# Down-projection phase: one weight unit per group multiplied directly in fp32 rather than as a hi/lo split, with semaphore bookkeeping, ring release, PE loop form and pick start adjusted

A Trainium2 kernel in raw Bass, reviewed for correctness before it was run.

## The reference

~~~python
import jax, jax.numpy as jnp
from jax import lax
import numpy as np
D_MODEL = 2048
BATCH = 1
SEQ = 256
DEPTH = 1
D_MIX = D_MODEL
D_CONF = D_MIX // 2
D_SC = D_MIX - D_CONF
CONF_KERNEL = 31
SC_KERNEL = 3
D_IN_PROJ = 2 * D_CONF + 3 * D_SC
PEER_HEADS = 8
N_KEYS = 128
N_EXPERTS = N_KEYS * N_KEYS
D_KEY = 256
D_HALF = D_KEY // 2
TOPK_HALF = 16
TOPK = 16
TOKEN_BLOCK = 128
LN_EPS = 1e-5
DEEPNORM_ALPHA = (2.0 * DEPTH) ** 0.25
DEEPNORM_BETA = (8.0 * DEPTH) ** -0.25
kernel_name = 'hybrid_conformer_shortconv_peer_layer'
def layer_norm(x, g, b):
    xf = x.astype(jnp.float32)
    mu = jnp.mean(xf, axis=-1, keepdims=True)
    var = jnp.mean(jnp.square(xf - mu), axis=-1, keepdims=True)
    y = (xf - mu) * lax.rsqrt(var + LN_EPS) * g.astype(jnp.float32) + b.astype(jnp.float32)
    return y.astype(x.dtype)
def causal_depthwise_conv(x, w, b):
    k, c = w.shape
    y = lax.conv_general_dilated(
        x, w[:, None, :].astype(x.dtype), window_strides=(1,), padding=[(k - 1, 0)],
        dimension_numbers=('NWC', 'WIO', 'NWC'), feature_group_count=c)
    return y + b
def peer_block(x_tok, w_q, sub_keys, peer_u, peer_v):
    t = x_tok.shape[0]
    q = (x_tok @ w_q).reshape(t, PEER_HEADS, 2, D_HALF)
    s = jnp.einsum('thpc,hpnc->thpn', q, sub_keys).astype(jnp.float32)
    s1, i1 = lax.top_k(s[:, :, 0], TOPK_HALF)
    s2, i2 = lax.top_k(s[:, :, 1], TOPK_HALF)
    cand = (s1[..., :, None] + s2[..., None, :]).reshape(t, PEER_HEADS, TOPK_HALF * TOPK_HALF)
    top_s, ci = lax.top_k(cand, TOPK)
    e1 = jnp.take_along_axis(i1, ci // TOPK_HALF, axis=-1)
    e2 = jnp.take_along_axis(i2, ci % TOPK_HALF, axis=-1)
    experts = e1 * N_KEYS + e2
    g = jax.nn.softmax(top_s, axis=-1)
    u_sel = peer_u[experts]
    act = jax.nn.gelu(jnp.einsum('td,thkd->thk', x_tok, u_sel), approximate=False)
    coef = act * g.astype(act.dtype)
    v_sel = peer_v[experts]
    return jnp.einsum('thk,thkd->td', coef, v_sel)
def setup_inputs(seed: int = 0) -> dict:
    key = jax.random.key(seed)
    ks = jax.random.split(key, 20)
    f32 = jnp.float32
    L = DEPTH
    def nrm(k, shape, scale):
        return jax.random.normal(k, shape, f32) * scale
    return {
        'x': jax.random.normal(ks[0], (BATCH, SEQ, D_MODEL), f32),
        'w_in': nrm(ks[1], (L, D_MODEL, D_IN_PROJ), D_MODEL ** -0.5),
        'b_in': nrm(ks[2], (L, D_IN_PROJ), 0.02),
        'conf_conv_w': nrm(ks[3], (L, CONF_KERNEL, D_CONF), CONF_KERNEL ** -0.5),
        'conf_conv_b': nrm(ks[4], (L, D_CONF), 0.02),
        'conf_ln_g': 1.0 + nrm(ks[5], (L, D_CONF), 0.02),
        'conf_ln_b': nrm(ks[6], (L, D_CONF), 0.02),
        'sc_conv_w': nrm(ks[7], (L, SC_KERNEL, D_SC), SC_KERNEL ** -0.5),
        'sc_conv_b': nrm(ks[8], (L, D_SC), 0.02),
        'w_out': nrm(ks[9], (L, D_MIX, D_MODEL), D_MIX ** -0.5 * DEEPNORM_BETA),
        'b_out': nrm(ks[10], (L, D_MODEL), 0.02),
        'ln1_g': 1.0 + nrm(ks[11], (L, D_MODEL), 0.02),
        'ln1_b': nrm(ks[12], (L, D_MODEL), 0.02),
        'w_q': nrm(ks[13], (L, D_MODEL, PEER_HEADS * D_KEY), D_MODEL ** -0.5),
        'sub_keys': nrm(ks[14], (L, PEER_HEADS, 2, N_KEYS, D_HALF), D_HALF ** -0.5),
        'peer_u': nrm(ks[15], (L, N_EXPERTS, D_MODEL), D_MODEL ** -0.5),
        'peer_v': nrm(ks[16], (L, N_EXPERTS, D_MODEL), DEEPNORM_BETA),
        'ln2_g': 1.0 + nrm(ks[17], (L, D_MODEL), 0.02),
        'ln2_b': nrm(ks[18], (L, D_MODEL), 0.02),
    }
def reference(x, w_in, b_in, conf_conv_w, conf_conv_b, conf_ln_g, conf_ln_b,
              sc_conv_w, sc_conv_b, w_out, b_out, ln1_g, ln1_b,
              w_q, sub_keys, peer_u, peer_v, ln2_g, ln2_b):
    splits = [D_CONF, 2 * D_CONF, 2 * D_CONF + D_SC, 2 * D_CONF + 2 * D_SC]
    for l in range(DEPTH):
        h = x @ w_in[l] + b_in[l]
        a_val, a_gate, sc_b, sc_c, sc_h = jnp.split(h, splits, axis=-1)
        a = a_val * jax.nn.sigmoid(a_gate)
        a = causal_depthwise_conv(a, conf_conv_w[l], conf_conv_b[l])
        a = jax.nn.silu(layer_norm(a, conf_ln_g[l], conf_ln_b[l]))
        s = sc_b * causal_depthwise_conv(sc_c * sc_h, sc_conv_w[l], sc_conv_b[l])
        y = jnp.concatenate([a, s], axis=-1) @ w_out[l] + b_out[l]
        x = layer_norm(DEEPNORM_ALPHA * x + y, ln1_g[l], ln1_b[l])
        x_blocks = x.reshape(-1, TOKEN_BLOCK, D_MODEL)
        wq_l, sk_l, u_l, v_l = w_q[l], sub_keys[l], peer_u[l], peer_v[l]
        f = lax.map(lambda xb: peer_block(xb, wq_l, sk_l, u_l, v_l), x_blocks)
        f = f.reshape(x.shape)
        x = layer_norm(DEEPNORM_ALPHA * x + f, ln2_g[l], ln2_b[l])
    return x
_drawn_inputs = setup_inputs
def setup_inputs(seed=0):
    import zlib
    import numpy as np
    out = dict(_drawn_inputs(seed))
    spreads = {}
    factors = {'conf_ln_g': 2.901, 'conf_ln_b': 3.508, 'sc_conv_b': 2.734, 'ln2_g': 2.826, 'ln2_b': 2.842}
    for name, (base, spread) in spreads.items():
        noise = np.random.default_rng([zlib.crc32(name.encode()), seed]).standard_normal(out[name].shape)
        drawn = base * np.exp(spread * noise) if base else spread * noise
        out[name] = __import__('jax').numpy.asarray(drawn.astype(out[name].dtype))
    for name, factor in factors.items():
        out[name] = (out[name] * factor).astype(out[name].dtype)
    return out
~~~

## The kernel before

This version passed the check below.

Parts that the change does not touch are left out, as marked.

~~~python
import concourse.bass as bass
from concourse import mybir
from contextlib import ExitStack
P = 128
T = 256
TB = T // P
D = 2048
KT = D // P
HALF = KT // 2
CONF_TILES = 8
SC_TILES = 8
TAPS = 31
SC_TAPS = 3
HEADS = 8
TOPK = 16
N_KEYS = 128
DCH = 512
NCH = D // DCH
GROUP = 4
GROUPS = N_KEYS // GROUP
BATCH = 8
INNER = 2
OUTER = BATCH // INNER
JOINED = 2
JCOLS = JOINED * DCH
NB = T // BATCH
PICKS = HEADS * TOPK
ROWS = 4
PICKS_IN = 8
PART_OF_TILE = 2
DUMP_ENDS = [16, 32, 48, 64, 80, 96, 112, 120, 124, 126, N_KEYS]
DUMPS = len(DUMP_ENDS)
PARTS = 2
LOWER = 2.0 ** 11
EXPONENT = 0x7F800000
FRACTION = 0x007FFFFF
ONE = 0x3F800000
ALPHA = 2.0 ** 0.25
EPS = 1e-5
RAW = 4
SPLIT = 4
LEAD = 3
HLEAD = LEAD + 1
U_CONF = 0
U_SC = U_CONF + 2 * 2 * CONF_TILES
U_OUT = U_SC + 3 * 2 * SC_TILES
U_Q = U_OUT + NCH * HALF
U_UP = U_Q + 2 * 2 * HEADS
U_DOWN = U_UP + 2 * N_KEYS
U_END = U_DOWN + 2 * NCH * GROUPS
EXP_AT = 5
SEL_AT = 14
U_ROUTED = U_UP + 36
GATE0 = 18
WIDE0 = GATE0
GATE_STEP = 3
COEF0_AT = 122
X1_BACK_AT, LN2_AT, PIECE_STEP = 64, 112, 6
DUMP_TILES = [115, 116, 117, 118, 119, 120, 121, 123, 126, 127]
LAST = 4
ORDER = [0, 2, 1, 3]
G_LAST = GROUPS - LAST
G_EARLY = 18
U_LAST = U_DOWN + 2 * NCH * G_LAST
# ... lines 65 to 74 left out
DOWN_ORDER = [(g, j, h) for g in range(G_LAST) for j in ORDER for h in range(2)] + \
    [(g, j, h) for j in ORDER for g in range(G_LAST, GROUPS) for h in range(2)]
def blocks_of(j):
    return [0] if j < JOINED else [0, 1]
X1_ORDER = [(0, 0), (0, 1), (0, 2), (1, 0), (1, 1), (0, 3), (1, 2), (1, 3)]
X1_HALF = 5
LN2_VECTOR = [(1, 0), (1, 1), (0, 0), (0, 1), (0, 2)]
LN2_POOL = [(1, 2), (1, 3), (0, 3)]
RAW_LATE = 3
RING = RAW + RAW_LATE
U_DEEP = U_DOWN + RAW
def raw_slot(u):
    return (u - U_DEEP) % RING if isinstance(u, int) and u >= U_DEEP else u % RAW
def raw_loads(u):
    before = U_DEEP // RAW if raw_slot(u) < RAW else 0
    return before + (u - U_DEEP) // RING + 1
def raw_before(u):
    if u < U_DEEP:
        return u - RAW
    if u - RING >= U_DEEP:
        return u - RING
    return u - RAW if raw_slot(u) < RAW else None
V_UNITS = 2 * JOINED * GROUPS
PICK0 = 10
COPY0, COPY1 = 24, U_DOWN - 8
def pick_unit(k):
    return U_DOWN + PICK0 + (U_LAST - U_DOWN + 16 - PICK0) * k // PICKS
def acts_issued(k):
    n = max(0, k - ROWS + 1)
    return min(PICKS, PICKS_IN + min(2 * n, n + PICKS_IN))
PC_B = 0
PC_CW = PC_B + 2 * CONF_TILES + 3 * SC_TILES
PC_CB = PC_CW + CONF_TILES * TAPS
PC_LG = PC_CB + CONF_TILES
PC_LB = PC_LG + CONF_TILES
PC_SW = PC_LB + CONF_TILES
PC_SB = PC_SW + SC_TILES * SC_TAPS
PC_END = PC_SB + SC_TILES
def build(nc, x_t, x_nat, w_in, w_out, w_q, u_w, v_w, params, sub_keys, b_out, ln1_g, ln1_b, ln2_g, ln2_b, out):
    f32 = mybir.dt.float32
    f32r = mybir.dt.float32r
    bf16 = mybir.dt.bfloat16
    f16 = mybir.dt.float16
    u32 = mybir.dt.uint32
    ALU = mybir.AluOpType
    ACT = mybir.ActivationFunctionType
    AX = mybir.AxisListType
    ds = bass.ds
    ctx = ExitStack()
    with ctx:
        def sb(name, shape, dt, where=ctx):
            return where.enter_context(nc.sbuf_tensor(name, shape, dt))
        def sem(name):
            return ctx.enter_context(nc.semaphore(name))
# ... lines 129 to 213 left out
        down2.close()
        def raw_of(u):
            slot = raw_slot(u)
            return raw[:, slot, :] if slot < RAW else raw_late[:, slot - RAW, :]
        def parts_of(u):
            if isinstance(u, int) and u >= U_END - SPLIT:
                return tail_hi[u % SPLIT], tail_lo[u % SPLIT]
# ... lines 221 to 225 left out
        x1_dram = nc.dram_tensor("x1_spill", [TB, P, D], f32, kind="Internal").ap()
        hid_dram = nc.dram_tensor("hid_spill", [P * N_KEYS * P, 1], f32, kind="Internal").ap()
        hid_tiles = hid_dram.rearrange("(p c t) o -> p c (t o)", c=N_KEYS, p=P, t=P)
        v_rows = nc.dram_tensor("v_rows", [N_KEYS * N_KEYS, JOINED * DCH], f32, kind="Internal").ap()
        v_rows_of = v_rows.rearrange("(p g e) (j c) -> p g e j c", p=P, e=2, c=DCH)
        psum = ctx.enter_context(nc.psum_tensor("psum", [P, 8, DCH], f32))
# ... lines 232 to 245 left out
        def x1_bank(b, d):
            return y_banks[d][b]
        def v_bank(j, b):
            return bank[2 + j if j < JOINED else 4 + 2 * (j - JOINED) + b]
        picked = psum[:, 0:JOINED, :].rearrange("p k c -> p (k c)")
# ... lines 251 to 338 left out
        v_copied = [sem(f"v_copied{i}") for i in range(2)]
        rows_in = [sem(f"rows_in{i}") for i in range(ROWS)]
        picked_done = sem("picked_done")
        out_done = sem("out_done")
        block = ctx.enter_context(nc.Block())
        coef_at = {down_unit(g, 0): g + 1 for g in range(G_LAST)}
        for g in range(G_LAST + 1, GROUPS):
            coef_at[down_unit(G_EARLY + 2 * (g - G_LAST), 0) + 4] = g
        PER_HEAD = 2 * 10 + 2 + 10
        def wait_lo(engine, u, slot_u):
            slot = slot_u % SPLIT
            engine.wait_ge(lo_done[slot], u - slot + SPLIT)
        def vector_takes(u):
            return u < U_Q or u >= U_ROUTED
        @block.sync
        def _(sp):
            def load(u, src):
                if u >= RAW:
                    before = raw_before(u)
                    if before is None:
                        sp.wait_ge(used, USED0 + U_DOWN)
                    else:
                        wait_lo(sp, before, before)
                sp.dma_start(raw_of(u), src).then_inc(raw_in[raw_slot(u)], 16)
            def load_x(c):
                sp.dma_start(xt_raw[:, 4 * c:4 * c + 4, :], x_t[:, 4 * c:4 * c + 4, :]).then_inc(xt_in[c], 16)
            load(0, w_in[0])
            load_x(0)
            load_x(1)
            load(1, w_in[1])
            load_x(2)
            load_x(3)
            load(2, w_in[2])
            load(3, w_in[3])
            def copy_unit(n):
                g, j, h = n // (2 * JOINED), n // 2 % JOINED, n % 2
                sp.dma_start(v_rows_of[:, 2 * g + h, :, j, :],
                             v_w[2 * NCH * g + 2 * j + h].rearrange("p (e c) -> p e c", c=DCH))\
                    .then_inc(v_copied[n % 2], 16)
            def copies_by(u):
                return V_UNITS * min(max(u - COPY0, 0), COPY1 - COPY0) // (COPY1 - COPY0)
            def stream(src, base, first, end):
                for n in range(first, end):
                    u = base + n
# ... lines 383 to 385 left out
            stream(w_in, 0, RAW, 4 * RAW)
            sp.dma_start(acc[:, :, :], x_nat.rearrange("(b p) d -> p b d", p=P)).then_inc(xn_in, 16)
            stream(w_in, 0, 4 * RAW, 7 * RAW)
            sp.dma_start(bo[:, :], b_out.to_broadcast([P, D])).then_inc(bo_in, 16)
            stream(w_in, 0, 7 * RAW, 10 * RAW)
            sp.dma_start(keys[:, :], sub_keys).then_inc(keys_in, 16)
            stream(w_in, 0, 10 * RAW, U_OUT)
            stream(w_out, U_OUT, 0, U_Q - U_OUT)
            for dst, src in ((ln_g, ln1_g), (ln_b, ln1_b)):
                sp.dma_start(dst, src.to_broadcast([P, D])).then_inc(ln1_in, 16)
            for n, half_unit in enumerate((0, 2, 1, 3)):
                load(U_Q + n, w_q[half_unit])
                for m in range(copies_by(U_Q + n), copies_by(U_Q + n + 1)):
                    copy_unit(m)
            stream(w_q, U_Q, RAW, 2 * RAW)
            sp.wait_ge(x1_done, TB * NCH)
            sp.dma_start(x1_dram.rearrange("b p d -> p b d"), acc[:, :, :]).then_inc(x1_out, 16)
            stream(w_q, U_Q, 2 * RAW, U_UP - U_Q)
            stream(u_w, U_UP, 0, U_DOWN - U_UP)
            for n, (g, j, h) in enumerate(DOWN_ORDER):
                if n == X1_BACK_AT:
                    sp.wait_ge(x1_out, 16)
                    sp.wait_ge(hid_out, 16 * DUMPS)
                    sp.wait_ge(clo_done, 5)
                if n == LN2_AT:
                    sp.wait_ge(clo_done, 9)
                i, at = divmod(n - X1_BACK_AT, PIECE_STEP)
                if at == 0 and 0 <= i < TB * NCH:
                    sl = slice(i % NCH * DCH, (i % NCH + 1) * DCH)
                    sp.dma_start(res[:, i // NCH, sl], x1_dram[i // NCH, :, sl]).then_inc(res_in, 16)
                i, at = divmod(n - LN2_AT, PIECE_STEP)
                if at == 0 and 0 <= i < 2 * NCH:
                    sl = slice(i % NCH * DCH, (i % NCH + 1) * DCH)
                    dst, src = ((ln2g, ln2_g), (ln2b, ln2_b))[i // NCH]
                    sp.dma_start(dst[:, sl], src[:, sl].to_broadcast([P, DCH])).then_inc(ln2_in, 16)
                load(U_DOWN + n, v_w[2 * NCH * g + 2 * j + h])
            for n, (b, d) in enumerate(LN2_VECTOR):
                sp.wait_ge(fin, n + 1)
                sp.dma_start(out[b * P:(b + 1) * P, d * DCH:(d + 1) * DCH],
                             res[:, b, d * DCH:(d + 1) * DCH]).then_inc(out_done, 16)
            sp.wait_ge(out_done, 16 * NCH * TB)
        @block.gpsimd
        def _(pool):
# ... lines 429 to 440 left out
            nc.gpsimd.affine_select(out=ident[:, :], in_=ident[:, :], compare_op=ALU.not_equal, fill=1.0,
                                    base=0, pattern=[[-1, P]], channel_multiplier=1).then_inc(pool_done, 1)
            def stream_rest(first, end):
                assert first % RAW == 0 and end % RAW == 0
                with pool.Fori(first // RAW, end // RAW) as i:
                    for s in range(RAW):
                        if not vector_takes(end - RAW + s):
                            pool.wait_ge(hi_done, RAW * i + s + 1)
                            nc.gpsimd.tensor_tensor(w_lo[s][:, :], raw[:, s, :], w_hi[s][:, :].bitcast(f32),
                                                    ALU.subtract).then_inc(lo_done[s], SPLIT)
            stream_rest(U_Q, U_UP)
            stream_rest(U_UP, U_ROUTED)
            def gather_rows(k):
                if k >= ROWS:
                    pool.wait_ge(picked_done, k - ROWS + 1)
                nc.gpsimd.indirect_dma_start(
                    rows[k % ROWS][:, :], None, v_rows,
                    bass.IndirectOffsetOnAxis(sp_idx[:, 1, k:k + 1], 0)).then_inc(rows_in[k % ROWS], 16)
            def gather_acts(first, end):
                for k in range(first, end):
                    nc.gpsimd.indirect_dma_start(
# ... lines 462 to 464 left out
            for done in v_copied:
                pool.wait_ge(done, 16 * V_UNITS // 2)
            pool.wait_ge(used, USED0 + U_DOWN)
            pool.wait_ge(g_folded, NB)
            gather_rows(0)
# ... lines 470 to 474 left out
                gather_rows(k)
                gather_acts(acts_issued(k - 1), acts_issued(k))
            pool.wait_ge(ln2_in, 16 * 2 * NCH)
            for n, (b, d) in enumerate(LN2_POOL):
                sl = slice(d * DCH, (d + 1) * DCH)
                pool.wait_ge(normed, 2 * n + 2)
                nc.gpsimd.tensor_tensor(res[:, b, sl], res[:, b, sl], ln2g[:, sl], ALU.mult).then_inc(pool_ln, 1)
                pool.wait_ge(pool_ln, n + 1)
                nc.gpsimd.tensor_tensor(res[:, b, sl], res[:, b, sl], ln2b[:, sl], ALU.add).then_inc(fin_pool, 1)
        @block.scalar
        def _(act):
            def hi(u, slot_u):
                if isinstance(u, int) and u >= U_DEEP:
                    act.wait_ge(raw_in[raw_slot(u)], 16 * raw_loads(u))
                else:
                    act.wait_ge(raw_in[slot_u % RAW], 16 // RAW * (u - slot_u % RAW) + 16)
                if isinstance(u, int) and u >= U_END - SPLIT:
                    act.wait_ge(clo_done, 23)
                    act.wait_ge(hid_out, 16 * DUMPS)
                elif not isinstance(u, int) or u >= SPLIT:
                    act.wait_ge(used, USED0 + u - (SPLIT - 1))
                nc.scalar.activation(parts_of(slot_u)[0][:, :], raw_of(slot_u), ACT.Copy).then_inc(hi_done, 1)
            def x_hi(c):
                act.wait_ge(xt_in[c], 16)
                nc.scalar.activation(xt_hi[:, 4 * c:4 * c + 4, :], xt_raw[:, 4 * c:4 * c + 4, :],
                                     ACT.Copy).then_inc(xhi_done, 1)
            hi(0, 0)
            act.dma_start(prm[:, :], params).then_inc(prm_in, 16)
            x_hi(0)
            x_hi(1)
            hi(1, 1)
            x_hi(2)
            x_hi(3)
            hi(2, 2)
            hi(3, 3)
            act.wait_ge(prm_in, 16)
            with act.Fori(0, CONF_TILES // 2) as i:
                for b in range(2):
                    u = U_CONF + 8 * i + 4 * b
                    t = 2 * i + b
                    for s in range(3):
                        hi(u + HLEAD + s, U_CONF + 4 * b + HLEAD + s)
                    act.wait_ge(used, USED0 + u + 4)
                    act.wait_ge(glu_done, GLU0 + t - 1)
                    nc.scalar.activation(sig[:, b, :], bank[2 + b][:, 0:T], ACT.Sigmoid,
# ... lines 520 to 523 left out
            with act.Fori(0, SC_TILES // 4) as i:
                for b in range(4):
                    u = U_SC + 24 * i + 6 * b
                    t = 4 * i + b
                    for s in range(2, 5):
                        hi(u + HLEAD + s, U_SC + 6 * b + HLEAD + s)
                    act.wait_ge(used, USED0 + u + 6)
                    act.wait_ge(s_done, S0 + t - 1)
                    nc.scalar.activation(hval[:, b % 2, :], bank[2 + b % 2][:, 0:T], ACT.Identity,
# ... lines 533 to 536 left out
                    nc.scalar.activation(mix_hi[:, ds(CONF_TILES + t, 1), :].rearrange("p a t -> p (a t)"), smix[:, :],
                                         ACT.Copy).then_inc(s_hi_done, 1)
            def stream_hi(first, n):
                for u in range(first, first + n):
                    hi(u, u)
# ... lines 542 to 550 left out
            for h in range(2):
# ... lines 552 to 556 left out
                nc.scalar.activation(mix_hi[:, 4 * h:4 * h + 4, :], cacc[:, 1, 4 * h:4 * h + 4, :],
                                     ACT.Copy).then_inc(a_hi_done, 1)
                stream_hi(o + 13 + h, 1)
            stream_hi(o + 15, 13)
# ... lines 561 to 570 left out
            def scores_out(t):
                act.wait_ge(s_ready, t + 1)
                nc.scalar.activation(s_all[:, t, :], bank[6 + t % 2][:, 0:T], ACT.Copy).then_inc(s_copied, 1)
            for t in range(2 * HEADS):
                u = U_Q + 2 * t
                hi(u + HLEAD, u + HLEAD)
                if t:
                    scores_out(t - 1)
                act.wait_ge(used, USED0 + (u + 2 if t else u + 3))
                if t >= 2:
                    act.wait_ge(s_ready, t - 1)
                nc.scalar.activation(q_t[t % 2][:, :], bank[4 + t % 2][:, 0:T], ACT.Copy).then_inc(qt_done, 1)
                hi(u + HLEAD + 1, u + HLEAD + 1)
            def gelu(c):
                n = gated_tokens(c)
                act.wait_ge(used, USED0 + U_UP + 2 * c + 2)
                if c == 0:
                    act.wait_ge(x1_out, 16)
# ... lines 589 to 601 left out
            def dump(n):
                c0, c1 = DUMP_ENDS[n - 1] if n else 0, DUMP_ENDS[n]
                act.wait_ge(g_folded, NB)
                if c1 > GATE0:
                    act.wait_ge(hid_done, c1 - GATE0)
                act.dma_start(hid_tiles[:, c0:c1, :], hid[:, c0:c1, P:T]).then_inc(hid_out, 16)
            def gates_out(m):
                e = gate_tile(m)
# ... lines 610 to 612 left out
                if m:
                    act.wait_ge(g_folded, m)
                nc.scalar.activation(gtmp[:, 0:e, :], gate_part(0, 0, e), ACT.Copy).then_inc(g_copied, 1)
            def coef_hi(g):
                act.wait_ge(g_folded, NB)
                if GROUP * (g + 1) > GATE0:
                    act.wait_ge(hid_done, GROUP * (g + 1) - GATE0)
                if g == 1:
                    act.wait_ge(used, USED0 + U_DOWN)
                elif 2 <= g <= G_LAST:
                    act.wait_ge(used, USED0 + down_unit(g - 2, NCH - 1) + 2)
                elif g > G_LAST:
                    act.wait_ge(clo_done, 15)
# ... lines 626 to 630 left out
                nc.scalar.activation(hi_c[:, :, :], hid[:, mine, :], ACT.Copy)\
                    .then_inc(chi_done if g <= G_LAST else chi_late, 1)
            for c in range(N_KEYS):
                u = U_UP + 2 * c
                hi(u + HLEAD, u + HLEAD)
                if c == 0:
                    scores_out(2 * HEADS - 1)
                if c == EXP_AT:
                    act.wait_ge(rt_exp_in, 1)
                    nc.scalar.activation(sel[:, 2], sel[:, 2], ACT.Exp).then_inc(rt_exp, 1)
                if c == SEL_AT:
                    act.wait_ge(sel_tr, 1)
                    nc.scalar.activation(gate[:, :], bank[6][:, 0:T], ACT.Copy).then_inc(tabs_copied, 1)
                    nc.scalar.activation(tab2[:, :], bank[5][:, 0:T], ACT.Copy).then_inc(tabs_copied, 1)
                for m in range(NB):
                    if gate_tile(m) == c:
                        gates_out(m)
                hi(u + HLEAD + 1, u + HLEAD + 1)
                gelu(c)
                if c in DUMP_TILES:
                    dump(DUMP_TILES.index(c))
                if c == COEF0_AT:
                    coef_hi(0)
            for u in range(U_DOWN, U_END):
                if u + HLEAD < U_END:
                    hi(u + HLEAD, u + HLEAD)
                if u in coef_at:
                    coef_hi(coef_at[u])
                if u == U_DOWN + 1:
                    dump(DUMPS - 1)
            n_normed = 0
            for turn, b in enumerate((1, 0)):
                act.wait_ge(ln_var, TB + turn + 1)
                nc.scalar.activation(rstd[:, b, :], mv[:, b, 1:2], ACT.Sqrt).then_inc(ln_std, 1)
                nc.scalar.activation(neg_mean[:, b, :], mv[:, b, 0:1], ACT.Copy, scale=-1.0).then_inc(neg_done, 1)
                act.wait_ge(neg_done, turn + 1)
                mine = [d for block, d in LN2_POOL if block == b]
                for d in mine:
                    nc.scalar.activation(res[:, b, d * DCH:(d + 1) * DCH], x2_place(b, d),
                                         ACT.Identity, bias=neg_mean[:, b, :]).then_inc(normed, 1)
                    n_normed += 1
                    act.wait_ge(ln2_rstd, turn + 1)
                    act.wait_ge(normed, n_normed)
                    nc.scalar.activation(res[:, b, d * DCH:(d + 1) * DCH], res[:, b, d * DCH:(d + 1) * DCH],
                                         ACT.Copy, scale=rstd[:, b, :]).then_inc(normed, 1)
                    n_normed += 1
            for n, (b, d) in enumerate(LN2_POOL):
                act.wait_ge(fin_pool, n + 1)
                act.dma_start(out[b * P:(b + 1) * P, d * DCH:(d + 1) * DCH],
                              res[:, b, d * DCH:(d + 1) * DCH]).then_inc(out_done, 16)
        @block.vector
        def _(dve):
            tt = nc.vector.tensor_tensor
            ts = nc.vector.tensor_scalar
            stt = nc.vector.scalar_tensor_tensor
            def lo(u, slot_u):
                if vector_takes(slot_u):
                    dve.wait_ge(hi_done, u + 1)
                    hi_w, lo_w = parts_of(slot_u)
                    tt(lo_w[:, :], raw_of(slot_u), hi_w[:, :].bitcast(f32),
                       ALU.subtract).then_inc(lo_done[slot_u % SPLIT], SPLIT)
            def stream_lo(first, n):
                for u in range(first, first + n):
                    lo(u, u)
            credits = ((used, USED0), (glu_done, GLU0), (s_done, S0), (taps_done, TAPS0))
            for n, (credit, count) in enumerate(credits):
                nc.vector.memset(stats[:, 0, 0, n:n + 1], 0.0).then_inc(credit, count)
            def x_lo(c):
                dve.wait_ge(xhi_done, c + 1)
                tt(xt_lo[:, 4 * c:4 * c + 4, :], xt_raw[:, 4 * c:4 * c + 4, :],
                   xt_hi[:, 4 * c:4 * c + 4, :].bitcast(f32), ALU.subtract).then_inc(xlo_done, 1)
            lo(0, 0)
            x_lo(0)
            x_lo(1)
            lo(1, 1)
            x_lo(2)
            x_lo(3)
            lo(2, 2)
            dve.wait_ge(prm_in, 16)
            dve.wait_ge(pool_done, 5)
            def tap(t, k, first_wait):
                a = apad[:, ds(t, 1), k:k + T]
# ... lines 713 to 753 left out
            def x1_lo(n):
                b, d = X1_ORDER[n]
                dve.wait_ge(x1hi_done, n + 1)
                tt(xt_lo[:, 4 * d:4 * d + 4, b * P:(b + 1) * P], x1_bank(b, d)[:, :].rearrange("p (k t) -> p k t", t=P),
                   xt_hi[:, 4 * d:4 * d + 4, b * P:(b + 1) * P].bitcast(f32), ALU.subtract).then_inc(x1lo_done, 1)
            H1 = 14
            stream_lo(U_CONF + LEAD, 4)
# ... lines 761 to 779 left out
            LO_AT = (1, 4, 7, 10, 13, H2 - 1)
            MIX_AT = 9
            with dve.Fori(0, SC_TILES // 4) as i:
                for b in range(4):
# ... lines 784 to 800 left out
                    for k in range(H2):
# ... lines 802 to 809 left out
                        if k == MIX_AT:
                            dve.wait_ge(s_hi_done, t + 1)
                            tt(mix_lo[:, ds(CONF_TILES + t, 1), :].rearrange("p a t -> p (a t)"), smix[:, :],
                               mix_hi[:, ds(CONF_TILES + t, 1), :].bitcast(f32).rearrange("p a t -> p (a t)"),
                               ALU.subtract).then_inc(s_done, 1)
            o = U_OUT + LEAD
            dve.wait_ge(taps_done, TAPS0 + T1 + H2 * CONF_TILES)
# ... lines 817 to 828 left out
            tt(cacc[:, 0, :, :], cacc[:, 0, :, :], bank[0][:, 0:T].unsqueeze(1).to_broadcast([P, CONF_TILES, T]),
               ALU.subtract).then_inc(cen_done, 1)
            dve.wait_ge(sq_done, 1)
            sum_tiles(1, sqsum_done)
# ... lines 833 to 844 left out
            for h in range(2):
                dve.wait_ge(a_hi_done, h + 1)
                tt(mix_lo[:, 4 * h:4 * h + 4, :], cacc[:, 1, 4 * h:4 * h + 4, :],
                   mix_hi[:, 4 * h:4 * h + 4, :].bitcast(f32), ALU.subtract).then_inc(a_lo_done, 1)
                stream_lo(o + 14 + h, 1)
            lo_next = o + 16
# ... lines 851 to 893 left out
            NEG = -3.0e38
# ... lines 895 to 931 left out
            R = [PER_HEAD * HEADS]
# ... lines 933 to 1011 left out
            dve.wait_ge(tabs_done, 5)
            tt(gate_r[:, :], gate_m[:, :].bitcast(f32), gate_t[:, 0, :], ALU.subtract).then_inc(tabs_done, 1)
            dve.wait_ge(tabs_done, 6)
            nc.vector.tensor_scalar_mul(gate_t[:, 1, :], gate_r[:, :], LOWER).then_inc(tabs_done, 1)
# ... lines 1016 to 1041 left out
            def gates_in(m):
# ... lines 1043 to 1050 left out
                dve.wait_ge(gelu_done, PART_OF_TILE * e)
                tt(hid[:, 0:e, sl], hid[:, 0:e, sl], gtmp[:, 0:e, :], ALU.mult).then_inc(g_folded, 1)
            def add_halves(c):
                dve.wait_ge(used, USED0 + U_UP + 2 * c + 2)
                both = bank[c % 2]
                nc.vector.tensor_reduce(bank[6 + c % 2][:, T:2 * T], both.rearrange("p (a t) -> p t a", a=2), AX.X,
                                        ALU.add).then_inc(halves_added, 1)
            def gate_tile_of(c):
                n = gated_tokens(c)
                dve.wait_ge(gelu_done, PART_OF_TILE * (c + 1))
                tt(hid[:, c, 0:n], bank[6 + c % 2][:, 0:n], hid[:, c, 0:n], ALU.mult).then_inc(hid_done, 1)
            def coef_lo(g):
                hi_c, lo_c = c_sets[coef_slot(g)]
# ... lines 1064 to 1066 left out
                else:
                    dve.wait_ge(chi_late, g - G_LAST)
                tt(lo_c[:, :, :], hid[:, mine, :], hi_c[:, :, :].bitcast(f32), ALU.subtract)\
                    .then_inc(clo_done if g <= G_LAST else clo_late, 1)
            def pick_coefs(n):
                sl = slice(PICKS_IN * n, PICKS_IN * (n + 1))
# ... lines 1073 to 1094 left out
                    add_halves(c - 1)
                if u >= U_ROUTED:
                    lo(u, u)
                if c > GATE0:
                    gate_tile_of(c - 1)
                if c > GATE0 and m < NB and at == 1:
                    onehot1(m)
                if c > GATE0 and m < NB and at == 2:
                    onehot2(m)
                if u + 1 >= U_ROUTED:
                    lo(u + 1, u + 1)
                if c > GATE0 and m < NB and at == 2:
                    gated(m)
                if c >= GATE0 and at == 0 and m - 1 < NB:
                    gates_in(m - 1)
                if c == COEF0_AT + 1:
                    coef_lo(0)
            def add_down(b, d):
                return link(stt(x2_in(b, d), columns(res, b, d), ALPHA, x2_in(b, d), ALU.mult, ALU.add))
            add_halves(N_KEYS - 1)
            for u in range(U_DOWN, U_END):
                if u + LEAD < U_END:
                    lo(u + LEAD, u + LEAD)
                if u == U_DOWN:
                    gate_tile_of(N_KEYS - 1)
                if u in coef_at:
                    coef_lo(coef_at[u])
                for k in range(PICKS):
                    if pick_unit(k) == u:
                        pick(k)
                p, n = (u - U_LAST) // (2 * LAST), (u - U_LAST) % (2 * LAST)
                if u >= U_LAST and p and n in (2, 4):
                    j, b = ORDER[p - 1], n // 2 - 1
                    if b in blocks_of(j):
                        dve.wait_ge(used, USED0 + U_LAST + 2 * LAST * p)
                        dve.wait_ge(res_in, 16 * TB * NCH)
                        chunk_stats(b, j, add_down(b, j), x2_in)
                if u >= U_LAST and p == NCH - 1 and n in (5, 6):
                    dve.wait_ge(picked_done, PICKS)
                    chunk_stats(1, n - 5, add_down(1, n - 5), x2_in)
            def centre2(b, d):
                return centre(b, d, ln2g[:, :], x2_in)
            def scale2(b, d, needs):
# ... lines 1138 to 1151 left out
            scale2(1, 1, c11)
            dve.wait_ge(used, USED0 + U_END)
            chunk_stats(0, d, add_down(0, d), x2_in)
            moments(0)
# ... lines 1156 to 1164 left out
        def _(pe):
            mm = nc.tensor.matmul
            def stationary_unit(u, slot_u, half, dst, x_ready=None):
                wait_lo(pe, u, slot_u)
                hi_w, lo_w = w_hi[slot_u % SPLIT], w_lo[slot_u % SPLIT]
                for k in range(HALF):
# ... lines 1171 to 1177 left out
                    i = mm(dst, lo_w[:, sl], xt_hi[:, kk, :], start=False, stop=en)
                i.then_inc(used, 1)
            def wide_unit(u, slot_u, half, both):
                wait_lo(pe, u, slot_u)
                hi_w, lo_w = w_hi[slot_u % SPLIT], w_lo[slot_u % SPLIT]
                for k in range(HALF):
# ... lines 1184 to 1190 left out
                    if en:
                        i = mm(both, hi_w[:, sl], x_both, start=False, stop=True)
                i.then_inc(used, 1)
            pe.wait_ge(pool_done, 5)
            for _ in range(28):
# ... lines 1196 to 1204 left out
            with pe.Fori(0, SC_TILES // 4) as i:
                for b in range(4):
# ... lines 1207 to 1210 left out
                    for w in range(3):
                        for h in range(2):
                            n = 6 * b + 2 * w + h
                            stationary_unit(U_SC + 24 * i + n, U_SC + n, h, bank[2 * w + b % 2][:, 0:T])
            def out_units(u0, k0, d, first, last):
                whole = not (last and d == NCH - 1)
                for n, blocks in [(n, [0, 1]) for n in range(4)] if whole else [(n, [b]) for b in (0, 1) for n in range(4)]:
# ... lines 1218 to 1233 left out
                    if 1 in blocks:
                        i.then_inc(used, 1)
                    elif n == 3:
                        i.then_inc(y0_done, 1)
            for d in range(2):
                out_units(U_OUT + 4 * d, CONF_TILES, d, True, False)
            pe.wait_ge(csum_done, 3)
            mm(bank[0][:, 0:T], ones[:, :], cacc[:, 1, 0, :], start=True, stop=True).then_inc(mean_done, 1)
            out_units(U_OUT + 8, CONF_TILES, 2, True, False)
            pe.wait_ge(sqsum_done, 3)
            mm(bank[2][:, 0:T], ones[:, :], cacc[:, 1, 0, :], start=True, stop=True).then_inc(var_done, 1)
            pe.wait_ge(veps_done, 1)
            out_units(U_OUT + 12, CONF_TILES, 3, True, False)
# ... lines 1247 to 1259 left out
            def scores(t):
# ... lines 1261 to 1266 left out
                i.then_inc(s_ready, 1)
            def up_half(c, h, c_ring, wide=False):
                u = U_UP + 2 * c + h
                if h == 0 and not (isinstance(c, int) and c < 2):
# ... lines 1271 to 1294 left out
            pe.wait_ge(qt_done, 2 * HEADS)
            def up(c, c_ring, between=None, wide=False):
                up_half(c, 0, c_ring, wide)
                if between:
# ... lines 1299 to 1321 left out
            for c in range(SEL_AT // 2 * 2, GATE0):
                up(c, c, transpose_selections if c == SEL_AT else None)
            def gate_round(i, first):
                for r in range(2 * GATE_STEP):
                    m = 2 * i + r // GATE_STEP
                    up(GATE0 + 2 * GATE_STEP * i + r, r, (lambda: gate_batch(m)) if r % GATE_STEP == 0 else None, True)
            gate_round(0, True)
            with pe.Fori(1, NB // 2) as i:
                gate_round(i, False)
            with pe.Fori((GATE0 + GATE_STEP * NB) // 2, N_KEYS // 2) as i:
                for r in range(2):
                    up(2 * i + r, r, None, True)
            def down(u, ur, j, h, pair, blocks, first=False, last=False):
                wait_lo(pe, u, ur)
                hi_w, lo_w = parts_of(ur)
                hi_c, lo_c = pair
                for e in range(2):
                    w1, w2 = hi_w[:, e * DCH:(e + 1) * DCH], lo_w[:, e * DCH:(e + 1) * DCH]
                    st, en = first and h == 0 and e == 0, last and h == 1 and e == 1
                    n = 2 * h + e
                    for b in blocks:
                        c1, c2 = hi_c[:, n, b * P:(b + 1) * P], lo_c[:, n, b * P:(b + 1) * P]
                        mm(v_bank(j, b), c1, w1, start=st, stop=False)
                        mm(v_bank(j, b), c1, w2, start=False, stop=False)
                        i = mm(v_bank(j, b), c2, w1, start=False, stop=en)
                return i
            def group(g, slot, first=False):
                pe.wait_ge(clo_done, g + 1)
                for i, j in enumerate(ORDER):
                    if first and j == 0:
                        pe.wait_ge(g_added, 2 * NB)
                    if first and j == 3:
                        pe.wait_ge(hid_done, N_KEYS - GATE0)
                    for h in range(2):
                        n = 2 * i + h
                        down(U_DOWN + 2 * NCH * g + n, U_DOWN + n, j, h, c_sets[slot], blocks_of(j), first)\
                            .then_inc(used, 1)
            group(0, 0, True)
            with pe.Fori(0, (G_LAST - 2) // 2) as p:
                for b in range(2):
                    group(2 * p + 1 + b, 1 - b)
            group(G_LAST - 1, 1)
            for j in ORDER[:-1]:
                for g in range(G_LAST, GROUPS):
                    if j == ORDER[0] and g == G_LAST:
                        pe.wait_ge(clo_done, G_LAST + 1)
                    elif j == ORDER[0]:
                        pe.wait_ge(clo_late, g - G_LAST)
                    for h in range(2):
                        u = down_unit(g, j) + h
                        down(u, u, j, h, c_sets[coef_slot(g)], blocks_of(j), False, g == GROUPS - 1).then_inc(used, 1)
            for b in (1, 0):
                for g in range(G_LAST, GROUPS):
                    for h in range(2):
                        u = down_unit(g, NCH - 1) + h
                        i = down(u, u, NCH - 1, h, c_sets[coef_slot(g)], [b], False, g == GROUPS - 1)
                        if not b:
                            i.then_inc(used, 1)
                if b:
                    i.then_inc(v1_done, 1)
_OUT_SHAPE = (1, T, D)
def kernel(**inputs):
    import numpy as _np
# ... lines 1385 to 1419 left out
    for name, value in laid.items():
        value = _np.ascontiguousarray(value)
        arrays[f"in_{name}_dram"] = value
        args.append(nc.dram_tensor(f"in_{name}_dram", value.shape, _mybir.dt.from_np(value.dtype),
                                   kind="ExternalInput").ap())
    args.append(nc.dram_tensor("out_dram", _OUT_SHAPE[1:], _mybir.dt.float32, kind="ExternalOutput").ap())
# ... lines 1426 to 1429 left out
~~~

## The change

In groups 2 to 27 of the down phase, the sixth weight unit skips ScalarE's hi copy and VectorE's lo subtraction. TensorE instead multiplies the fp32 `hid` tiles with the fp32 `raw` slot in two matmuls per unit, in place of six f32r matmuls. The next hi and lo increments are doubled so that `hi_done` and `lo_done` keep their unit numbering, and the slot of such a unit is released by `used`. The group loop on TensorE is unrolled because the seven-slot raw ring needs concrete unit numbers, and the picks start three units later.

~~~diff
--- before.py
+++ after.py
@@ -93,11 +93,14 @@
         return u - RAW
     if u - RING >= U_DEEP:
         return u - RING
     return u - RAW if raw_slot(u) < RAW else None
+UNSPLIT = {U_DOWN + 2 * NCH * g + 5 for g in range(2, G_LAST)}
 V_UNITS = 2 * JOINED * GROUPS
-PICK0 = 10
+PICK0 = 13
 COPY0, COPY1 = 24, U_DOWN - 8
+def unsplit(u):
+    return isinstance(u, int) and u in UNSPLIT
 def pick_unit(k):
     return U_DOWN + PICK0 + (U_LAST - U_DOWN + 16 - PICK0) * k // PICKS
 def acts_issued(k):
     n = max(0, k - ROWS + 1)
@@ -356,8 +359,10 @@
                 if u >= RAW:
                     before = raw_before(u)
                     if before is None:
                         sp.wait_ge(used, USED0 + U_DOWN)
+                    elif unsplit(before):
+                        sp.wait_ge(used, USED0 + before + 1)
                     else:
                         wait_lo(sp, before, before)
                 sp.dma_start(raw_of(u), src).then_inc(raw_in[raw_slot(u)], 16)
             def load_x(c):
@@ -492,9 +497,10 @@
                     act.wait_ge(clo_done, 23)
                     act.wait_ge(hid_out, 16 * DUMPS)
                 elif not isinstance(u, int) or u >= SPLIT:
                     act.wait_ge(used, USED0 + u - (SPLIT - 1))
-                nc.scalar.activation(parts_of(slot_u)[0][:, :], raw_of(slot_u), ACT.Copy).then_inc(hi_done, 1)
+                nc.scalar.activation(parts_of(slot_u)[0][:, :], raw_of(slot_u), ACT.Copy)\
+                    .then_inc(hi_done, 2 if isinstance(u, int) and unsplit(u - 1) else 1)
             def x_hi(c):
                 act.wait_ge(xt_in[c], 16)
                 nc.scalar.activation(xt_hi[:, 4 * c:4 * c + 4, :], xt_raw[:, 4 * c:4 * c + 4, :],
                                      ACT.Copy).then_inc(xhi_done, 1)
@@ -651,9 +657,9 @@
                     dump(DUMP_TILES.index(c))
                 if c == COEF0_AT:
                     coef_hi(0)
             for u in range(U_DOWN, U_END):
-                if u + HLEAD < U_END:
+                if u + HLEAD < U_END and not unsplit(u + HLEAD):
                     hi(u + HLEAD, u + HLEAD)
                 if u in coef_at:
                     coef_hi(coef_at[u])
                 if u == U_DOWN + 1:
@@ -687,9 +693,11 @@
                 if vector_takes(slot_u):
                     dve.wait_ge(hi_done, u + 1)
                     hi_w, lo_w = parts_of(slot_u)
                     tt(lo_w[:, :], raw_of(slot_u), hi_w[:, :].bitcast(f32),
-                       ALU.subtract).then_inc(lo_done[slot_u % SPLIT], SPLIT)
+                       ALU.subtract).then_inc(lo_done[slot_u % SPLIT], lo_step(u))
+            def lo_step(u):
+                return 2 * SPLIT if isinstance(u, int) and unsplit(u - SPLIT) else SPLIT
             def stream_lo(first, n):
                 for u in range(first, first + n):
                     lo(u, u)
             credits = ((used, USED0), (glu_done, GLU0), (s_done, S0), (taps_done, TAPS0))
@@ -1112,9 +1120,9 @@
             def add_down(b, d):
                 return link(stt(x2_in(b, d), columns(res, b, d), ALPHA, x2_in(b, d), ALU.mult, ALU.add))
             add_halves(N_KEYS - 1)
             for u in range(U_DOWN, U_END):
-                if u + LEAD < U_END:
+                if u + LEAD < U_END and not unsplit(u + LEAD):
                     lo(u + LEAD, u + LEAD)
                 if u == U_DOWN:
                     gate_tile_of(N_KEYS - 1)
                 if u in coef_at:
@@ -1344,24 +1352,31 @@
                         mm(v_bank(j, b), c1, w1, start=st, stop=False)
                         mm(v_bank(j, b), c1, w2, start=False, stop=False)
                         i = mm(v_bank(j, b), c2, w1, start=False, stop=en)
                 return i
+            def down_unsplit(u, g, j, h, first=False, last=False):
+                pe.wait_ge(raw_in[raw_slot(u)], 16 * raw_loads(u))
+                for e in range(2):
+                    st, en = first and h == 0 and e == 0, last and h == 1 and e == 1
+                    i = mm(v_bank(j, 0), hid[:, GROUP * g + 2 * h + e, 0:P], raw_of(u)[:, e * DCH:(e + 1) * DCH],
+                           start=st, stop=en)
+                return i
             def group(g, slot, first=False):
                 pe.wait_ge(clo_done, g + 1)
                 for i, j in enumerate(ORDER):
                     if first and j == 0:
                         pe.wait_ge(g_added, 2 * NB)
                     if first and j == 3:
                         pe.wait_ge(hid_done, N_KEYS - GATE0)
                     for h in range(2):
-                        n = 2 * i + h
-                        down(U_DOWN + 2 * NCH * g + n, U_DOWN + n, j, h, c_sets[slot], blocks_of(j), first)\
-                            .then_inc(used, 1)
+                        u = U_DOWN + 2 * NCH * g + 2 * i + h
+                        if unsplit(u):
+                            down_unsplit(u, g, j, h, first).then_inc(used, 1)
+                        else:
+                            down(u, u, j, h, c_sets[slot], blocks_of(j), first).then_inc(used, 1)
             group(0, 0, True)
-            with pe.Fori(0, (G_LAST - 2) // 2) as p:
-                for b in range(2):
-                    group(2 * p + 1 + b, 1 - b)
-            group(G_LAST - 1, 1)
+            for g in range(1, G_LAST):
+                group(g, g % 2)
             for j in ORDER[:-1]:
                 for g in range(G_LAST, GROUPS):
                     if j == ORDER[0] and g == G_LAST:
                         pe.wait_ge(clo_done, G_LAST + 1)
~~~

## The check

The check is the build for the chip, then a run in the instruction-level simulator with its race detector on. The run must end, and the outputs must be finite and agree with the reference within bounds. The ways it can end:

A. it passes
B. a data race: two accesses to the same memory (SBUF, PSUM or DRAM) that nothing orders, a PSUM bank conflict among them
C. a semaphore race: a wait that different increments can meet, or an increment or clear that is not ordered with a wait and can change what the wait sees
D. deadlock or hang: instructions wait on each other for ever, whether the build finds the cycle, the simulator stops, or the run times out
E. NaN or inf turns up in an output or on the way
F. wrong values: finite, but they differ from the reference by more than the check allows
G. a read of memory that was never written or still holds another tile's data, or an access out of bounds
H. the build refuses the kernel: no space, an operand or instruction that the hardware rules do not allow, or a check of the builder such as low-precision accumulation
I. the chip stops the program with an error

## The review, before the run

**Which units.** `U_DOWN` = 400, so `UNSPLIT` is 421, 429, …, 621, all equal to 5 mod 8 and in split slot 1. Offset 5 in a group is `ORDER[2]` = 1 with h = 1. There `blocks_of(1)` is `[0]`, so writing only `v_bank(j, 0)` covers the same output as `down`. Tiles `GROUP * g + 2 * h + e` match `n = 2 * h + e` of the split sets.

**hi_done.** `lo(u)` waits for u+1. After hi(420) the count is 421. hi(421) is skipped, and hi(422) adds 2, giving 423, which is what lo(422) needs. No remaining wait asks for 422.

**lo_done[1].** lo(417) leaves 420. lo(425) adds `2 * SPLIT`, giving 428 = 425-1+4. Nobody waits for 424: TensorE takes `down_unsplit`, and SP's load(428) takes the `unsplit(before)` branch. The last case, 621, is repaired by lo(625), which is issued.

**Raw ring.** TensorE waits `raw_in[raw_slot(u)]` for `16 * raw_loads(u)`, the count hi used. The next load of the slot is u+7, behind `used >= USED0 + before + 1`. That increment sits on the last matmul of the unit, so overwrite and read are ordered, and two loads never share the semaphore in flight.

**Split slot reuse.** hi(425) waits for `used` ≥ USED0+422. Slot 1 was last read by unit 417, so this is stronger than needed.

**hid, the place that deserves the least trust.** TensorE now reads `hid` after `clo_done` has passed g+1. Later writers gated by `clo_done` appear to reuse that storage, though the aliases are in omitted lines. Each visible one was checked against the unsplit reads:
- The x1 reload at n=64 needs `clo_done` 5, so groups up to 4, last read by unit 437. SP already waited for unit 453 when issuing load(460).
- The LN2 loads at n=112 need 9, so groups up to 8, unit 469. SP waited for unit 501 at load(508).
- Late coefficient sets need 15, so groups up to 14, unit 517. ACT reaches `coef_hi(29)` at u=564, after hi(568) waited for `used` ≥ USED0+565. VectorE's half follows through `chi_late`.
- Tail parts need 23, so groups up to 22, unit 581. hi(652) follows hi(651), which waited for USED0+648. The tail lo follows `hi_done`.

All are ordered by earlier waits in the writer's own stream. An unseen VectorE scratch in `hid`, guarded only by program order after `coef_lo`, could still break this.

**hid contents.** `coef_lo(g)` follows `coef_hi(g)`, which waits `g_folded` and `hid_done`. TensorE's wait on `clo_done` therefore also orders the final gated values.

**Deadlock.** load(428) stops SP until unit 421 ends. Unit 421 needs its already issued load and units up to 420. `coef_hi(2)` runs at u=408, and its own wait on `used` asks only for unit 407. hi(428) itself waits for USED0+425, so the new wait closes no cycle.

**Unrolled loop.** `group(g, g % 2)` gives the old slots: 1 for g=1, 0 for g=2, 1 for g=27. Split units stay below 652, so `parts_of(u)` returns the ordinary slots. `used` still rises once per unit.

**Picks.** `pick_unit` runs from 413 to 638, at most one per unit, all before the `picked_done` wait at u=653.

**Build and numerics.** `raw` and `hid` act as fp32 operands without bitcast, and each output is 512 fp32, one bank. The bank accumulates with `start=False` after group 0 began it. Direct fp32 products should be no worse than the three-term split. The Trainium skill's TensorE page allows a 128×512 moving operand for all dtypes.

Chances: A 86%, B 6%, C 1%, D 2%, E 0.5%, F 2%, G 0.5%, H 1.5%, I 0.5%.

Forecast: A

## The result

The version passed the check. It also gave the right result on a Trainium2 chip.

## Which parts matter

Each of these was run through the same check:

- the change without its part at lines 496 to 655 (from `nc.scalar.activation(parts_of(slot_u)[0][:, :], raw_of(slot_u), ACT.Co`) of the kernel before: failed with a data race ("RaceCondition: Single-core race (core 0) / WRITE(raw) without proper synchronization with prior op READ(raw) which is Activation instruction #808, but this WRITE is only synchronized with Activation instructions through #807. The current op is SDMA packets on HWDGE queue of SP (qSPDynamicHW) engines 0,1,2,3,4,5,6,7,8,9,10,11,12,13,14,15 (#566 on engine 0). / Prior Instruction I-4751 : ACT Activation wait:S[used]>=419 out=[dt.float32r@w_hi1_set:[[1024, 128], [1, 1024]]] in=[dt.float32@raw_set+3072:[[4096, 128], [1, 1024]], 0, 1, 0] func=ActivationFunction")
- the change without its part at lines 691 to 691 (from `ALU.subtract).then_inc(lo_done[slot_u % SPLIT], SPLIT)`) of the kernel before: deadlocked ("DeadlockException: Deadlock detected! / simulate(): machine quiescent with 40 timeline(s) still parked — deadlock: /   core 0 I-10124: parked on SemWait { wait: SyncWait { sync_type: semaphore, id: 107, ant_name: Some("hi_done"), wait_mode: sem_ge_imm, wait_value: Some(431), wait_reg: None }, receive_overhead_ns: 11 }")
- the change without its part at lines 1348 to 1363 (from `def group(g, slot, first=False):`) of the kernel before: deadlocked ("DeadlockException: Deadlock detected! / simulate(): machine quiescent with 41 timeline(s) still parked — deadlock: /   core 0 I-10106: parked on SemWait { wait: SyncWait { sync_type: semaphore, id: 107, ant_name: Some("hi_done"), wait_mode: sem_ge_imm, wait_value: Some(426), wait_reg: None }, receive_overhead_ns: 11 }")

## Why

The change skips two producers for units 421, 429, …, 621 and keeps every counter, slot and reader consistent. Three runs with a part left out show that those parts depend on each other.

**`lo_done[1]` numbering.** lo(417) leaves 420 and lo(421) is never issued. lo(425) adds `2 * SPLIT`, so the count reaches 428, which is what `wait_lo` asks for unit 425.

Without this part the run deadlocked, with a wait on `hi_done` for 431.
- `dve.wait_ge(hi_done, u + 1)` makes that lo(430), since lo(429) is skipped.
- In VectorE order, lo(425) has already run and left only 424. The next increment of `lo_done[1]` would be lo(433), which comes after lo(430).
- In ScalarE order, hi(430) waits for `used` to reach `USED0` + 427, so for unit 426.
- In TensorE order, unit 426 follows unit 425, which waits for 428.
- So TensorE waits for VectorE, VectorE for ScalarE, and ScalarE for TensorE. The message prints only the `hi_done` wait; the rest follows from the code.

**TensorE must take the other path.** The run without the `group` part kept `down` and `wait_lo` for unit 421, which need 424. Only lo(425) could raise the count past 420. The printed wait for 426 is lo(425), which needs hi(425). hi(425) waits for `USED0` + 422, so for unit 421, which is the unit TensorE is stuck on. That run dropped the branch and the unrolled loop together. By the code, `unsplit` tests `isinstance(u, int)`, so a loop register would never take the branch; this alone was not run.

**Raw slot release.** load(428) reuses the slot of unit 421 after `sp.wait_ge(used, USED0 + before + 1)`. That covers TensorE's read only.

In the run without the ScalarE part, ScalarE still copied the unit, and the detector reported an SP write to `raw` against that read. The printed instruction reads `raw_set+3072`, slot 3, and writes `w_hi1_set`. Units in raw slot 3 and split slot 1 are 421, 449, and so on. The wait for 419 fits 421 with `USED0` = 1, since 449 would need a negative credit. Up to the end of unit 421, TensorE waits on nothing derived from that copy, so this value of `used` does not order it. The skipped hi is thus part of the ordering as well as a saving.

**`hi_done` numbering.** hi(420) leaves 421 and hi(422) adds 2, giving the 423 that lo(422) waits for. Dropping only this doubling was not run.

**Load arrival.** TensorE waits on `16 * raw_loads(u)`. Slot 3 has 101 loads before unit 404, then those of 407, 414 and 421: 104 in all, which is what `raw_loads(421)` returns.

**`hid` lifetime.** TensorE now reads `hid` after `clo_done`. The visible writers gated by `clo_done` have already waited for later units. For example, SP waited for unit 453 before the x1 reload, which needs groups 0 to 4, last read by unit 437. The full run reported no race here.

**Not settled.** The SP branch alone was not run. By the code, `wait_lo` for 424 would be met by lo(425), which follows unit 421 through hi(425), so it may only delay the load. The need for `PICK0 = 13` was not run. The aliases of `hid` are in omitted lines.

## On a chip

This version also gave the right result on a Trainium2 chip, as the result states. A semaphore count short of the full total of the overlapping DMAs does not by itself show that an earlier DMA's data has all landed; the Trainium skill's "DMA: Bandwidth & Descriptors" reports such stale reads when two in-flight DMAs share a semaphore. Here the code closes that for these units, since the next load of the slot is issued only after `used` shows the unit finished.

## The review in hindsight

The forecast was right. The deciding step was counting each semaphore with real units: `hi_done` 421 to 423 across the skipped unit, and `lo_done[1]` 420 to 428. It then checked that no remaining wait asked for a skipped value. The left-out runs support this: without the doubled `lo_done` step the kernel deadlocked, and so it did when TensorE kept waiting for the skipped lo.

The second strong step was treating `hid` as a buffer with a longer lifetime and comparing each visible overwrite with the last unsplit read. The x1 reload needs unit 437 finished and SP had waited for 453; the LN2 loads need 469 and SP had waited for 501. That closed the most plausible race for the visible writers, and the run found none.

The ring argument, "That increment sits on the last matmul of the unit, so overwrite and read are ordered", holds because the same change also removes ScalarE's and VectorE's reads of that slot. The review describes those removals under other headings. The run without the ScalarE part shows that the ring depends on ScalarE's removal.

## What to carry to other kernels

When one item of a counted pipeline skips a stage, move together the producer's skip, the make-up increment, the consumer's wait and the buffer release; here, leaving out any of three of these parts gave a race or a deadlock. When a slot's release wait moves to a different semaphore, list every engine that still reads the slot and check that the new semaphore orders each of them. When a consumer switches from a copy to the source buffer, compare every later writer of the source with the new last read.
